# A change to a kernel

A Trainium2 kernel in Tile for eight cores. Each change is traced through the code before it is run; then its result is given, and at the end why.

## The inputs

From the reference program:

~~~python
D_MODEL = 2048
BATCH = 1
SEQ = 256
DEPTH = 2
N_A_LAYERS = DEPTH // 2
N_B_LAYERS = DEPTH - N_A_LAYERS
SSM_GROUP = 16
SSM_GROUPS = D_MODEL // SSM_GROUP
SSM_STATE = 64
SCAN_CHUNK = 128
HEAD_DIM = 128
N_HEADS = D_MODEL // HEAD_DIM
DILATION_CFG = ((128, 1), (512, 4), (2048, 16))
N_GROUPS = len(DILATION_CFG)
ATTN_BLOCK = 128
D_FF = -(-8 * D_MODEL // (3 * 256)) * 256
EPS = 1e-6
kernel_name = 'yoco_s5_dilated_window_hybrid'
_drawn_inputs = setup_float32
def setup_float32(seed: int = 0) -> dict:
    key = jax.random.key(0)
    ks = jax.random.split(key, 24)
    f32 = jnp.float32
    d = D_MODEL
    qkv_w = N_HEADS * HEAD_DIM
    nrm = lambda k, shape, scale: jax.random.normal(k, shape, f32) * scale
    n_idx = jnp.arange(SSM_STATE, dtype=f32)
    x = jax.random.normal(ks[0], (BATCH, SEQ, d), f32)
    mix_norm = 1.0 + nrm(ks[1], (DEPTH, d), 0.02)
    ffn_norm = 1.0 + nrm(ks[2], (DEPTH, d), 0.02)
    ssm_a_re = -0.5 + nrm(ks[3], (N_A_LAYERS, SSM_GROUPS, SSM_STATE), 0.01)
    ssm_a_im = math.pi * n_idx + nrm(ks[4], (N_A_LAYERS, SSM_GROUPS, SSM_STATE), 0.01)
    ssm_log_dt = jax.random.uniform(ks[5], (N_A_LAYERS, SSM_GROUPS), f32, math.log(1e-3), math.log(1e-1))
    ssm_b_re = nrm(ks[6], (N_A_LAYERS, SSM_GROUPS, SSM_STATE, SSM_GROUP), SSM_GROUP ** -0.5)
    ssm_b_im = nrm(ks[7], (N_A_LAYERS, SSM_GROUPS, SSM_STATE, SSM_GROUP), SSM_GROUP ** -0.5)
    ssm_c_re = nrm(ks[8], (N_A_LAYERS, SSM_GROUPS, SSM_GROUP, SSM_STATE), SSM_STATE ** -0.5)
    ssm_c_im = nrm(ks[9], (N_A_LAYERS, SSM_GROUPS, SSM_GROUP, SSM_STATE), SSM_STATE ** -0.5)
    ssm_d = nrm(ks[10], (N_A_LAYERS, d), 1.0)
    w_glu = nrm(ks[11], (N_A_LAYERS, d, 2 * d), d ** -0.5)
    kv_norm = 1.0 + nrm(ks[12], (d,), 0.02)
    w_kv = nrm(ks[13], (d, 2 * qkv_w), d ** -0.5)
    k_norm = 1.0 + nrm(ks[14], (HEAD_DIM,), 0.02)
    w_q = nrm(ks[15], (N_B_LAYERS, d, N_GROUPS * qkv_w), d ** -0.5)
    q_norm = 1.0 + nrm(ks[16], (N_B_LAYERS, N_GROUPS, HEAD_DIM), 0.02)
    w_o = nrm(ks[17], (N_B_LAYERS, qkv_w, d), qkv_w ** -0.5)
    w_gate_up = nrm(ks[18], (DEPTH, d, 2 * D_FF), d ** -0.5)
    w_down = nrm(ks[19], (DEPTH, D_FF, d), D_FF ** -0.5)
    return {'x': x, 'mix_norm': mix_norm, 'ffn_norm': ffn_norm,
            'ssm_a_re': ssm_a_re, 'ssm_a_im': ssm_a_im, 'ssm_log_dt': ssm_log_dt,
            'ssm_b_re': ssm_b_re, 'ssm_b_im': ssm_b_im, 'ssm_c_re': ssm_c_re, 'ssm_c_im': ssm_c_im,
            'ssm_d': ssm_d, 'w_glu': w_glu, 'kv_norm': kv_norm, 'w_kv': w_kv, 'k_norm': k_norm,
            'w_q': w_q, 'q_norm': q_norm, 'w_o': w_o, 'w_gate_up': w_gate_up, 'w_down': w_down}
def setup_float32(seed=0):
    import zlib
    import numpy as np
    out = dict(_drawn_inputs(seed))
    spreads = {}
    factors = {'mix_norm': 5.224,
     'ffn_norm': 2.847,
     'ssm_a_re': 8.0,
     'kv_norm': 6.842,
     'k_norm': 8.0,
     'q_norm': 8.0}
    for name, (base, spread) in spreads.items():
        noise = np.random.default_rng([zlib.crc32(name.encode()), seed]).standard_normal(out[name].shape)
        drawn = base * np.exp(spread * noise) if base else spread * noise
        out[name] = jnp.asarray(drawn.astype(out[name].dtype))
    for name, factor in factors.items():
        out[name] = (out[name] * factor).astype(out[name].dtype)
    return out
def setup_inputs():
    return {k: jnp.asarray(v).astype(jnp.bfloat16) for k, v in setup_float32(0).items()}
~~~

## The kernel

This version passes the check below. Parts that the changes do not touch are left out, as marked.

~~~python
import math
from contextlib import ExitStack
import ml_dtypes
import numpy as np
import concourse.bass as bass
from concourse import mybir
F32 = mybir.dt.float32
BF16 = mybir.dt.bfloat16
F16 = mybir.dt.float16
ACT = mybir.ActivationFunctionType
ALU = mybir.AluOpType
AX = mybir.AxisListType
D = 2048
SEQ = 256
NK = 16
# ... lines 16 to 48 left out
def _consts():
    p = np.arange(128)
    ident = np.eye(128)
# ... lines 52 to 65 left out
    late = np.concatenate([dist] + masks, 1)
# ... lines 67 to 72 left out
def kernel(tc, ins, outs):
    nc = tc.nc
    V, A, P, T, S = nc.vector, nc.scalar, nc.gpsimd, nc.tensor, nc.sync
    out = outs[0]
    es = ExitStack()
    with es:
        misc = es.enter_context(tc.tile_pool(name="misc", bufs=1))
        work = es.enter_context(tc.tile_pool(name="work", bufs=2))
        comm = es.enter_context(tc.tile_pool(name="comm", bufs=1))
        wpool = es.enter_context(tc.tile_pool(name="wpool", bufs=1))
        ps = es.enter_context(tc.tile_pool(name="ps", bufs=1, space=bass.MemoryType.PSUM))
        def mmtile(name):
            return ps.tile([128, 512], F32, name=name, tag="mm", bufs=6)
        def tptile(name, dt=F32):
            return ps.tile([128, 512], dt, name=name, tag="tp", bufs=2)
        I32 = mybir.dt.int32
        def rsqrt(dst, x, n, lazy=False):
# ... lines 90 to 111 left out
        late_d = nc.inline_tensor(late_np, name="c_late")
        slope_d = nc.inline_tensor(_slopes(), name="c_slope")
# ... lines 114 to 116 left out
        are = s5p.tile([8, 128], BF16, name="are")
        aim = s5p.tile([8, 128], BF16, name="aim")
        cst = misc.tile([128, early_np.shape[1]], BF16, name="cst")
        xres_b = misc.tile([128, 2, 256], BF16, name="xres_b")
# ... lines 121 to 126 left out
        A.dma_start(out=ldt_in[:], in_=ins["ssm_log_dt"][0].rearrange("(a b) -> a b", b=2))
        S.dma_start(out=are[:], in_=ins["ssm_a_re"][0].rearrange("(a b) p -> a (b p)", b=2))
        S.dma_start(out=aim[:], in_=ins["ssm_a_im"][0].rearrange("(a b) p -> a (b p)", b=2))
        S.dma_start(out=cst[:], in_=early_d[:, :])
        S.dma_start(out=xres_b[:], in_=ins["x"][0].rearrange("(a p) d -> p a d", p=128))
# ... lines 132 to 137 left out
        S.dma_start(out=x32[:], in_=ins["x"][0].rearrange("(c s) d -> c s d", s=8))
        for ri, nm in enumerate(("re", "im")):
            S.dma_start(out=ct[:, ri], in_=ins["ssm_c_" + nm][0].rearrange("g h p -> h g p"))
        pid = S.partition_id()
        ident = cst[:, 0:128]
# ... lines 143 to 150 left out
        def hold(inst):
            hold_on[0] = inst
        def sync_on(inst, dep):
            tc.add_manual_dep(inst.ins, dep.ins.name, mybir.DependencyInfo(mybir.DependencyClass.Sync, mybir.DependencyReason.DATA), reason="pace")
        def wload(dst, src, depth=0):
            inst = S.dma_start(out=dst, in_=src)
            if hold_on[0] is not None:
                sync_on(inst, hold_on[0])
                hold_on[0] = None
            if depth and len(recent) >= depth:
                sync_on(inst, recent[-depth])
            recent.append(inst)
            return inst
        GQ = 4
        def gu_tiles(l):
            return [[wpool.tile([128, GQ, 2, CHUNKS[c][1]], BF16, name=f"wgu{c}{q}", tag=f"wgu{c}{q}") for q in range(NK // GQ)] for c in range(2)]
        def load_gu_part(ws, l, c, qs, depth=0):
            c0, cn, _ = CHUNKS[c]
            for q in qs:
                for j in range(2):
                    wload(ws[c][q][:, :, j],
                          ins["w_gate_up"][l, q * GQ * 128:(q + 1) * GQ * 128, bass.ds(pid * FFC + (j * FF + c0), cn)].rearrange("(k p) n -> p k n", p=128), depth)
        def load_gu(l):
            ws = gu_tiles(l)
            for c in range(2):
                load_gu_part(ws, l, c, range(4), 3)
            return ws
        def load_dn(pool, l):
            ws = [pool.tile([128, 6, 256], BF16, name=f"wdn{r}", tag=f"wdn{r}") for r in range(8)]
            depth = 3 if l else 0
            wd = [ins["w_down"][l, r * FFC:(r + 1) * FFC, :] for r in range(8)]
            for r, w in enumerate(ws):
                wload(w[:, 0:2], wd[r][0:256].rearrange("(j p) n -> p j n", p=128), depth)
            for r in range(8):
                half = 64 * (r % 2)
                wload(ws[r - r % 2][half:half + 64, 2], wd[r][256:320], depth)
            for r, w in enumerate(ws):
                wload(w[:, 3:6], wd[r][320:704].rearrange("(j p) n -> p j n", p=128), depth)
            return ws
        rows_loads = [
            lambda: S.dma_start(out=rows[0:4, :], in_=ins["mix_norm"].rearrange("l (k p) -> (l k) p", p=128)),
            lambda: S.dma_start(out=rows[4:6, :], in_=ins["kv_norm"].rearrange("(k p) -> k p", p=128)),
            lambda: S.dma_start(out=rows[6:8, :], in_=ins["ssm_d"][0].rearrange("(k p) -> k p", p=128)),
            lambda: S.dma_start(out=rows[8:12, :], in_=ins["ffn_norm"].rearrange("l (k p) -> (l k) p", p=128)),
            lambda: S.dma_start(out=rows[12:13, :], in_=ins["k_norm"].rearrange("(k p) -> k p", p=128)),
            lambda: S.dma_start(out=rows[13:16, :], in_=ins["q_norm"][0]),
        ]
        wglu = wpool.tile([128, NK, 2, 256], BF16, name="wglu", tag="wglu")
        for q in range(4):
            for j in range(2):
                wload(wglu[:, 4 * q:4 * q + 4, j],
                      ins["w_glu"][0, q * 512:(q + 1) * 512, bass.ds(pid * 256 + j * 2048, 256)].rearrange("(k p) n -> p k n", p=128))
                if rows_loads:
                    rows_loads.pop(0)()
        wgu1 = gu_tiles(0)
        load_gu_part(wgu1, 0, 0, range(4))
        load_gu_part(wgu1, 0, 1, (0,))
        gT = [comm.tile([128, 8, 256], F16, name=f"gT{h}", tag=f"gT{h}") for h in range(2)]
        x1T = [comm.tile([128, 8, 258], F16, name=f"x1T{h}", tag=f"x1T{h}") for h in range(2)]
        x2T = [comm.tile([128, 8, 258], F16, name=f"x2T{h}", tag=f"x2T{h}") for h in range(2)]
        ssT = s5p.tile([128, 8, 2], F32, name="ssT")
        nrmT = misc.tile([128, 8, 4], F32, name="nrmT")
        ctx = ExitStack()
        cc = ctx.enter_context(tc.collective(replica_groups=GROUPS, sems=4, shared_outs=[t[:] for t in gT] + [ssT[:], nrmT[:]]))
        sem_i = [0]
        def send(dst, src):
            sem = cc.sems[sem_i[0]]
            sem_i[0] += 1
            n = cc.remote_dma_broadcast_einops(dst[:], src, remote_sem=sem, repeat="R p f -> S p R f")
            cc.wait_inc(sem, n, acquire=[dst[:]])
        hb3 = lambda t: t.rearrange("a (b p) -> a b p", b=2)
        fl = lambda t: t[:].rearrange("p a b c -> p (a b c)")
        NP = 18
        ET = mybir.EngineType
        sched = tc.manual_schedule(engines={ET.DVE, ET.Activation, ET.Pool, ET.PE})
        sched.__enter__()
        hpi = s5p.tile([128, 1], F32, name="hpi")
        P.memset(hpi[:], math.pi / 2)
        St = [s5p.tile([128, 2, 8, 32], F16, name=f"St{h}") for h in range(2)]
        bm = s5p.tile([128, 2, 8, 2, 16], BF16, name="bm")
        P.memset(bm[:], 0.0)
        P.memset(St[0][:], 0.0)
        P.memset(St[1][:], 0.0)
        dt8 = s5p.tile([8, 2], F32, name="dt8")
        A.activation(dt8[:], ldt_in[:], ACT.Exp)
        rf = s5p.tile([8, 4, 128], F32, name="rf")
        dtb = dt8[:].unsqueeze(2).to_broadcast([8, 2, 64])
        P.tensor_scalar(rf[:, 2], are[:], -1e-4, None, ALU.min)
        P.tensor_copy(rf[:, 3], aim[:])
# ... lines 240 to 242 left out
        V.tensor_copy(identf[:], ident[0:8, 0:8])
        ssq = s5p.tile([128, 2], F32, name="ssq")
        junk = s5p.tile([128, 2, 256], BF16, name="junk")
        for h in range(2):
            A.activation(junk[:, h], xres_b[:, h], ACT.Square, accum_out=ssq[:, h:h + 1])
        parA = tptile("parA")
        parB = tptile("parB")
        for i in range(2):
            T.matmul(parA[:, i * 8:(i + 1) * 8], lhsT=rf[:, i], rhs=identf[:], start=True, stop=True)
        for i in range(2):
            T.matmul(parB[:, i * 8:(i + 1) * 8], lhsT=rf[:, 2 + i], rhs=identf[:], start=True, stop=True)
        bk = lambda a: a.unsqueeze(2).to_broadcast([128, NP, 8])
        bg_ = lambda a: a.unsqueeze(1).to_broadcast([128, NP, 8])
# ... lines 256 to 261 left out
        A.activation(mag[:], mk[:], ACT.Exp)
        V.tensor_tensor(a0[:], bk(kc), bg_(parA[:, 8:16]), ALU.mult)
        V.tensor_scalar(a1[:], a0[:], MAGIC, MAGIC, ALU.add, ALU.subtract)
        V.tensor_tensor(arg[:, 0], a0[:], a1[:], ALU.subtract)
        V.scalar_tensor_tensor(arg[:, 1], arg[:, 0], -1.0, arg[:, 0], ALU.mult, ALU.max)
        send(ssT, ssq[:])
# ... lines 268 to 270 left out
        A.copy(lrli[:].rearrange("p a b -> p (a b)"), parB[:, 0:16])
        A.activation(trig[:, 0], arg[:, 0], ACT.Sin, scale=SIN_SCALE)
        A.activation(trig[:, 1], arg[:, 1], ACT.Sin, scale=-SIN_SCALE, bias=hpi[:])
        bg = s5p.tile([128, 2, 8, 16], F16, name="bg")
        for ri in range(2):
            P.tensor_tensor(bg[:, ri], bt[:, ri], gmB[:], ALU.mult)
# ... lines 277 to 279 left out
        def warm(n):
            w = mmtile("warm")
            for _ in range(n):
                T.matmul(w[:], lhsT=ident, rhs=bx[0][:].rearrange("p a b c -> p (a b c)")[:, 0:512], start=True, stop=True)
# ... lines 284 to 388 left out
        R = s5p.tile([128, 32], F32, name="R")
# ... lines 390 to 392 left out
        for ri in range(2):
            for gp in range(8):
                for g2 in range(2):
                    o = (ri * 8 + gp) * 32
                    T.matmul(v_ps[64 * g2:64 * g2 + 64, o:o + 32], lhsT=G[:, ri, gp, 64 * g2:64 * g2 + 64], rhs=U[:, 2 * gp + g2], start=True, stop=True)
        vv = s5p.tile([128, 2, 8, 32], F16, name="vv")
        for h in range(2):
            A.copy(vv[:, :, :, 16 * h:16 * h + 16], v_ps[:].rearrange("p (a g c) -> p a g c", a=2, g=8)[:, :, :, 16 * h:16 * h + 16])
        A.copy(bm[0:64, :, :, 0], bg[0:64])
        A.copy(bm[64:128, :, :, 1], bg[64:128])
        for h in range(2):
            A.activation(dgr[:, h], ident, ACT.Copy, scale=rq[:, h:h + 1])
        uc_ps = [mmtile(f"uc_ps{h}") for h in range(2)]
        uc = s5p.tile([128, 2, 2, 128], F16, name="uc")
        for h in range(2):
            for t in range(2):
                T.matmul(uc_ps[h][:, t * 128:(t + 1) * 128], lhsT=xres_b[:, h, t * 128:(t + 1) * 128], rhs=dgr[:, h], start=True, stop=True)
            A.copy(uc[:, h].rearrange("p t k -> p (t k)"), uc_ps[h][:, 0:256])
        rows_ps = tptile("rows_ps")
        T.matmul(rows_ps[:, 0:16], lhsT=rows[:, :], rhs=ident[0:16, 0:16], start=True, stop=True)
        par = misc.tile([128, 18], F32, name="par")
        A.copy(par[:, 0:16], rows_ps[:, 0:16])
        warm(3)
        sw = lambda a, h: a[:, :, 16 * h:16 * h + 16].unsqueeze(1).to_broadcast([128, 2, 8, 16])
# ... lines 417 to 421 left out
        def rotate_in(h, between=lambda: None):
# ... lines 423 to 426 left out
            V.tensor_tensor(W[h][:, 0], t1[h][:, 0], t2[h][:, 1], ALU.add)
            V.tensor_tensor(W[h][:, 1], t1[h][:, 1], t2[h][:, 0], ALU.subtract)
        def scan(h):
            V.tensor_tensor_scan(fl(Z[h]), fl(rho), fl(W[h]), 0.0, ALU.mult, ALU.add)
        def rotate_out(h):
            V.tensor_tensor(t1[h][:], Z[h][:], sw(rcos, h), ALU.mult)
            V.tensor_tensor(t2[h][:], Z[h][:], sw(rsin, h), ALU.mult)
            V.tensor_tensor(St[h][:, 0, :, 1:17], t1[h][:, 0], t2[h][:, 1], ALU.subtract)
            V.tensor_tensor(St[h][:, 1, :, 1:17], t1[h][:, 1], t2[h][:, 0], ALU.add)
        OC = s5p.tile([128, 2, 8, 16, 9], F16, name="OC")
        ot = [s5p.tile([128, 8, 16, 9], F16, name=f"ot{i}") for i in range(4)]
        qv = lambda i: pc[:, i].unsqueeze(2).to_broadcast([128, 8, 16, 9])
        P.tensor_tensor(ot[3][:], qv(1), cx[0][:], ALU.mult)
        P.tensor_tensor(ot[2][:], qv(0), cx[1][:], ALU.mult)
        V.tensor_tensor(ot[0][:], qv(0), cx[0][:], ALU.mult)
        V.tensor_tensor(ot[1][:], qv(1), cx[1][:], ALU.mult)
        rotate_in(0, lambda: V.tensor_tensor(OC[:, 0], ot[0][:], ot[1][:], ALU.add))
        scan(0)
        V.tensor_tensor(OC[:, 1], ot[2][:], ot[3][:], ALU.subtract)
        rotate_out(0)
        P.tensor_tensor(cz[:], Z[0][:, :, :, 15], mag[:, 8, :].unsqueeze(1).to_broadcast([128, 2, 8]), ALU.mult)
        P.tensor_tensor(par[:, 16:18], par[:, 0:2], par[:, 6:8], ALU.mult)
        diagd = s5p.tile([128, 2, 128], F16, name="diagd")
        for t in range(2):
# ... lines 451 to 457 stand in the diff
            po = 32 * (gp % 4)
            for ri in range(2):
                T.matmul(
                    k_ps[po:po + 32, (gp // 4) * 128:(gp // 4) * 128 + 128],
                    lhsT=bm[:, ri, gp].rearrange("p a b -> p (a b)"), rhs=OC[:, ri, gp, :, 0:8], start=(ri == 0), stop=(ri == 1))
        ksb = s5p.tile([128, 2, 8, 16], F16, name="ksb")
        A.copy(ksb[:].rearrange("p t k h -> p t h k"), k_ps[:, 0:256].rearrange("p (t h k) -> p t h k", t=2, h=16))
        BD = s5p.tile([128, 2, 8, 8, 16], F16, name="BD")
        def make_bd(t, eng):
            eng.tensor_tensor(
                BD[:, t], ksb[:, t].unsqueeze(2).to_broadcast([128, 8, 8, 16]),
                m16.rearrange("p (a b) -> p a b", b=16).unsqueeze(1).to_broadcast([128, 8, 8, 16]), ALU.mult)
# ... lines 470 to 472 left out
        def intra(h):
            y_ps[h] = mmtile(f"y_ps{h}")
            yv = y_ps[h][:, 0:256].rearrange("p (t c s) -> p t c s", t=2, s=8)
            for t in range(2):
                T.matmul(y_ps[h][:, t * 128:(t + 1) * 128], lhsT=diagd[:, t], rhs=uc[:, h, t], start=(t == 0), stop=False, skip_group_check=True)
            for t in range(2):
                uv = uc[:, h, t].rearrange("p (c s) -> p c s", s=8)
                for k in range(8):
                    T.matmul(yv[:, t, :, k:8], lhsT=BD[:, t, k].rearrange("p a b -> p (a b)"), rhs=uv[:, :, 0:8 - k], start=False, stop=False, skip_group_check=True)
        def carry_out(h, evac):
            y2_ps = [tptile(f"y2_ps{h}{g2}") for g2 in range(2)]
            for gp in range(8):
                jj, aa = gp // 2, gp % 2
                for g2 in range(2):
                    for ri in range(2):
                        T.matmul(
# ... lines 489 to 492 left out
            for g2 in range(2):
                src = y2_ps[g2][:, 0:256].rearrange("p (a h t) -> p a h t", a=2, h=16)
                dst = y2[h][:, :, :, g2].rearrange("p t a h -> p a h t")
                evac[g2](dst, src)
        gpay = [work.tile([128, 2, 128], F16, name=f"gpay{h}", tag=f"gpay{h}", bufs=1) for h in range(2)]
        def finish(h):
            yv = y_ps[h][:, 0:256].rearrange("p (t c s) -> p t c s", t=2, s=8)
            for t in range(2):
                for jh in range(2):
                    jj = 2 * t + jh
                    for s in range(8):
                        T.matmul(
                            yv[64 * jh:64 * jh + 64, t, :, s],
                            lhsT=y2[h][:, s].rearrange("p a b h -> p (a b h)"),
                            rhs=ident[:, 32 * jj:32 * jj + 16], start=False, stop=(s == 7 and jh == 1 and t == 1), skip_group_check=True)
            act = A.activation(gpay[h][:].rearrange("p t k -> p (t k)"), y_ps[h][:, 0:256], ACT.Gelu_apprx_tanh, scale=1.0 / YS)
            send(gT[h], gpay[h][:].rearrange("p t k -> p (t k)"))
            hold(act)
            load_gu_part(wgu1, 0, 1, (1 + h,))
        carry_out(0, (A.copy, A.copy))
        intra(0)
        finish(0)
        warm(4)
        rotate_in(1)
        V.tensor_tensor(W[1][:, :, :, 0], W[1][:, :, :, 0], cz[:], ALU.add)
        scan(1)
        rotate_out(1)
# ... lines 520 to 526 stand in the diff
        sched.__exit__(None, None, None)
        ctx.close()
        s5.close()
        hcomm = es.enter_context(tc.tile_pool(name="hcomm", bufs=1, reuse_waits="tile"))
        hT = [[hcomm.tile([128, 8, 384], F16, name=f"hT{h}{c}", tag=f"hT{h}{c}") for c in range(2)] for h in range(2)]
        ctx = ExitStack()
        cc = ctx.enter_context(
            tc.collective(replica_groups=GROUPS, sems=8, shared_outs=[t[:] for t in x1T + x2T + hT[0] + hT[1]])
        )
        sem_i[0] = 0
        late = es.enter_context(tc.tile_pool(name="late", bufs=1, reuse_waits="tile"))
        X1 = misc.tile([128, 2, 256], F32, name="X1", tag="X1")
        X2 = misc.tile([128, 2, 256], F32, name="X2")
        sched = tc.manual_schedule(engines={ET.DVE, ET.Activation, ET.Pool, ET.PE, ET.SP})
        sched.__enter__()
        def emit(mms, inserts=None):
            inserts = inserts or {}
            first = None
            for i, m in enumerate(mms):
                if i in inserts:
                    inserts[i]()
# ... lines 548 to 579 stand in the diff
            t = row_mean(src)
            rr = work.tile([128, 1], F32, name="rs_r", bufs=4)
            rsqrt(rr[:], t[:], 1)
# ... lines 583 to 598 stand in the diff
            ms = []
            for k in range(NK):
                for j, p in enumerate((pg, pu)):
                    ms.append(lambda k=k, j=j, p=p: T.matmul(
                        p[:, 0:cn], lhsT=tok(xT, k), rhs=ws[ci][k // GQ][:, k % GQ, j], start=(k == 0), stop=(k == NK - 1)))
            return (pg, pu), ms
        def gu_post_a(ps_, rr, ci):
            cn = CHUNKS[ci][1]
            pg, pu = ps_
            sg = work.tile([128, 384], F32, name="sg")
            A.activation(sg[:, 0:cn], pg[:, 0:cn], ACT.Silu, scale=rr[:])
            hb = work.tile([128, 384], F16, name="hb")
            V.scalar_tensor_tensor(hb[:, 0:cn], pu[:, 0:cn], rr[:], sg[:, 0:cn], ALU.mult, ALU.mult)
            if ci == 0:
                A.copy(hb[:, 320:384], hb[:, 256:320])
            return hb
        def gu_post_b(hb, ci, dst):
            c0, cn, tiles = CHUNKS[ci]
            tp = tptile("htp")
            hp = work.tile([128, 384], F16, name="hp")
            for j, (o, n) in enumerate(tiles):
                T.matmul(tp[0:n, j * 128:(j + 1) * 128], lhsT=hb[:, o - c0:o - c0 + n], rhs=ident, start=True, stop=True)
            V.tensor_copy(hp[:], tp[:, 0:384])
            send(dst, hp[:])
        def pair_up(hd):
            pr = hd[0][64:128].rearrange("p (a b) n -> p a b n", b=2)
            V.tensor_copy(pr[:, :, 0, 256:384], pr[:, :, 1, 256:384])
        def dn_mm(wdn, hd):
            acc = mmtile("acc")
            order = [(0, r, j) for j in range(2) for r in range(8)] + [(0, r, 2) for r in (0, 2, 4, 6)] + [(1, r, j) for j in range(3) for r in range(8)]
            ms = []
            for i, (ci, r_, j) in enumerate(order):
                ms.append(lambda i=i, ci=ci, r_=r_, j=j: T.matmul(
# ... lines 632 to 647 stand in the diff
                wload(wkv[:, 4 * q:4 * q + 4, j],
                      ins["w_kv"][q * 512:(q + 1) * 512, bass.ds(pid * 256 + j * 2048, 256)].rearrange("(k p) n -> p k n", p=128))
        wq = late.tile([128, NK, 3, 256], BF16, name="wq")
        def load_wq(qs, depth=0):
            for q in qs:
# ... lines 653 to 662 stand in the diff
        h0 = gu_post_a(pa, rA, 0)
        pa, ms = gu_mm(x1T[0], wgu1, 1)
        emit(ms, {12: lambda: gu_post_b(h0, 0, hT[0][0])})
        h1 = gu_post_a(pa, rA, 1)
        rB = row_scale(x1T[1])
        pa, ms = gu_mm(x1T[1], wgu1, 0)
# ... lines 669 to 735 stand in the diff
            for g in range(3):
                for k in range(NK):
                    ms.append(lambda g=g, k=k: T.matmul(
                        pq[:, g * 128:(g + 1) * 128], lhsT=wq[:, k, g, hd * 128:(hd + 1) * 128].bitcast(F16), rhs=tok(x2T[h], k), start=(k == 0), stop=(k == NK - 1)))
            return pq, ms
        def q_post_a(pq):
# ... lines 742 to 749 stand in the diff
            nk = 128 * (h + 1)
            sq_ps = tptile("sq_ps")
            for g in range(3):
                T.matmul(sq_ps[:, g:g + 1], lhsT=sq[:, g * 128:(g + 1) * 128], rhs=ones1, start=True, stop=True)
# ... lines 754 to 763 stand in the diff
                V.scalar_tensor_tensor(s_[:, g], sps[g // 2 if h else 0][:, o:o + nk], qs[:, g:g + 1], biases[h][:, hd * 3 + g], ALU.mult, ALU.add)
            scf = scb[:, hd, 0:3 * nk]
            nm = work.tile([128, 1], F32, name="nm")
            V.tensor_reduce(nm[:], scf, AX.X, ALU.max, negate=True)
            e = late.tile([128, 3, 256], BF16, name="e", bufs=2)
            z = work.tile([128, 1], F32, name="z")
            A.activation(e[:, :, 0:nk], s_, ACT.Exp, bias=nm[:], accum_out=z[:])
            V.reciprocal(z[:], z[:])
            dz = late.tile([128, 128], BF16, name="dz", bufs=2)
            V.tensor_scalar(dz[:], ident, z[:], None, ALU.mult)
            att[h, hd] = (e, dz)
        def probs_mm(h, hd):
            nk = 128 * (h + 1)
            e, dz = att[h, hd]
            ep = tptile("ep")
            for kb_ in range(h + 1):
                for g in range(3):
                    T.matmul(ep[:, kb_ * 128:(kb_ + 1) * 128], lhsT=e[:, g, kb_ * 128:(kb_ + 1) * 128], rhs=dz[:], start=(g == 0), stop=(g == 2))
            et = late.tile([128, 256], BF16, name="et", bufs=2)
            A.copy(et[:, 0:nk], ep[:, 0:nk])
            att[h, hd] = et
        def values_mm(h, hd, ap_):
            et = att[h, hd]
            op = tptile("op")
            for kb_ in range(h + 1):
                T.matmul(op[:, 0:128], lhsT=vt[:, kb_, hd * 128:(hd + 1) * 128], rhs=et[:, kb_ * 128:(kb_ + 1) * 128], start=(kb_ == 0), stop=(kb_ == h))
            V.tensor_copy(ap_[:, hd], op[:, 0:128])
            if hd == 1:
                send(aT[h], ap_[:].rearrange("p a b -> p (a b)"))
        def wo_mm(h):
            acc = mmtile("oacc")
            return acc, [
                lambda k=k: T.matmul(acc[:, 0:256], lhsT=tok(aT[h], k), rhs=wo[:, k], start=(k == 0), stop=(k == NK - 1)) for k in range(NK)]
# ... lines 797 to 847 stand in the diff
        rA = row_scale(x3T[0])
        pa, ms = gu_mm(x3T[0], wgu2, 0)
        emit(ms, {16: lambda: probs_mm(1, 1), 22: lambda: values_mm(1, 1, ap_[1])})
        A.preload_act_table_set("silu_and_others")
        h0 = gu_post_a(pa, rA, 0)
        pa, ms = gu_mm(x3T[0], wgu2, 1)
        oB, mo = wo_mm(1)
# ... lines 855 to 862 stand in the diff
        outT = [comm.tile([128, 8, 256], BF16, name=f"outT{h}", tag=f"x2T{h}") for h in range(2)]
        ctx = ExitStack()
        cc = ctx.enter_context(
            tc.collective(replica_groups=GROUPS, sems=6, shared_outs=[t[:] for t in hT2[0] + hT2[1] + outT])
        )
        sem_i[0] = 0
        h1 = gu_post_a(pa, rA, 1)
        rB = row_scale(x3T[1])
        pa, ms = gu_mm(x3T[1], wgu2, 0)
        emit(ms, {4: lambda: gu_post_b(h0, 0, hT2[0][0]), 14: lambda: gu_post_b(h1, 1, hT2[0][1])})
        h2 = gu_post_a(pa, rB, 0)
        pa, ms = gu_mm(x3T[1], wgu2, 1)
        emit(ms, {12: lambda: gu_post_b(h2, 0, hT2[1][0])})
        h3 = gu_post_a(pa, rB, 1)
        pair_up(hT2[0])
        accA, ms = dn_mm(wdn2, hT2[0])
        emit(ms, {16: lambda: gu_post_b(h3, 1, hT2[1][1])})
        def finish_out(h, acc):
            xo = work.tile([128, 256], BF16, name="xo")
            V.tensor_tensor(xo[:], acc[:, 0:256], X3[:, h], ALU.add)
            send(outT[h], xo[:])
        finish_out(0, accA)
        pair_up(hT2[1])
        accB, ms = dn_mm(wdn2, hT2[1])
        emit(ms)
        finish_out(1, accB)
        for h in range(2):
            S.dma_start(out=out[0, h * 128:(h + 1) * 128, :], in_=outT[h][:].rearrange("p r n -> p (r n)"))
        sched.__exit__(None, None, None)
        ctx.close()
~~~

## The check

Each version is built for the chip and then run in the instruction-level simulator with its race detector on. The run must end, and the outputs must be finite and agree with the reference within bounds. A version can fail by a data race, a semaphore race, a deadlock, NaN or inf, wrong values, a read of memory that it has not written, or a refusal by the build. The simulator fills memory that was never written with NaN and refuses most reads of bytes that still belong to an earlier tile. Tile gives a tile its slot at its first write; tiles of one tag take their slots in the order in which the code first writes them, while other ready work may be reordered; a deadlock over slots is found when the kernel is built.

## Change 1, to the kernel above

~~~diff
--- before.py
+++ after.py
@@ -451,7 +451,7 @@
             P.tensor_scalar(diagd[:, t], ident, par[:, 16 + t:17 + t], YS, ALU.mult, ALU.mult)
         ffn_g = par[:, 8:12]
         gkq = misc.tile([128, 3], F32, name="gkq")
-        P.tensor_scalar(gkq[:], par[:, 13:16], par[:, 12:13], 1.0 / 256, ALU.mult, ALU.mult)
+        P.tensor_scalar(gkq[:], par[:, 13:16], par[:, 12:13], None, ALU.mult)
         P.tensor_copy(St[1][:, :, :, 0], St[0][:, :, :, 16])
         k_ps = tptile("k_ps")
         for gp in range(8):
@@ -520,7 +520,6 @@
         intra(1)
         carry_out(1, (V.tensor_copy, A.copy))
         finish(1)
-        warm(8)
         send(nrmT, par[:, 2:6])
         mixn1 = lambda k: nrmT[:, k // 2, k % 2:k % 2 + 1]
         kvn = lambda k: nrmT[:, k // 2, 2 + k % 2:3 + k % 2]
@@ -548,32 +547,30 @@
                 inst = m()
                 first = first or inst
             return first
-        def exit_a(xt):
+        def exit_a(write, xt):
             xb = work.tile([128, 256], F16, name="xb")
-            V.tensor_copy(xb[:], xt)
+            write(xb[:])
             pay = work.tile([128, 258], F16, name="pay")
             jk = work.tile([128, 256], BF16, name="jk")
-            sums = work.tile([128, 1], F32, name="sums")
-            A.activation(jk[:], xt, ACT.Square, accum_out=sums[:])
-            return xb, pay, sums
+            A.activation(jk[:], xb[:], ACT.Square, accum_out=pay[:, 256:258].bitcast(F32))
+            return xb, pay, lambda: write(xt)
         def exit_b(st, dst, gcols):
-            xb, pay, sums = st
-            hl = pay[:, 256:258].bitcast(BF16)
-            V.tensor_copy(hl[:, 0:1], sums[:])
-            V.tensor_tensor(hl[:, 1:2], sums[:], hl[:, 0:1], ALU.subtract)
-            tp = tptile("xtp")
+            xb, pay, rest = st
+            tps = [tptile("xtp"), mmtile("xtp1")]
             for k in range(2):
-                T.matmul(tp[:, k * 128:(k + 1) * 128], lhsT=xb[:, k * 128:(k + 1) * 128], rhs=ident, start=True, stop=True)
+                T.matmul(tps[k][:, 0:128], lhsT=xb[:, k * 128:(k + 1) * 128], rhs=ident, start=True, stop=True)
             if gcols is None:
-                last = V.tensor_copy(pay[:, 0:256], tp[:, 0:256])
+                A.copy(pay[:, 0:128], tps[0][:, 0:128])
+                last = V.tensor_copy(pay[:, 128:256], tps[1][:, 0:128])
             else:
-                A.activation(pay[:, 0:128], tp[:, 0:128], ACT.Copy, scale=gcols[:, 0:1])
-                last = V.tensor_scalar(pay[:, 128:256], tp[:, 128:256], gcols[:, 1:2], None, ALU.mult)
+                A.activation(pay[:, 0:128], tps[0][:, 0:128], ACT.Copy, scale=gcols[:, 0:1])
+                last = V.tensor_scalar(pay[:, 128:256], tps[1][:, 0:128], gcols[:, 1:2], None, ALU.mult)
             send(dst, pay[:])
+            rest()
             return last
         def row_mean(src):
             t = work.tile([128, 1], F32, name="rs_t", bufs=4)
-            V.tensor_reduce(t[:], src[:, :, 256:258].bitcast(BF16), AX.XY, ALU.add)
+            V.tensor_reduce(t[:], src[:, :, 256:258].bitcast(F32), AX.XY, ALU.add)
             V.tensor_scalar(t[:], t[:], 1.0 / D, EPS, ALU.mult, ALU.add)
             return t
         def row_scale(src):
@@ -583,16 +580,17 @@
             return rr
         tok = lambda src, k: src[:, k // 2, (k % 2) * 128:(k % 2) * 128 + 128]
         def glu_mm(h):
-            pt_ = mmtile("glu")
+            pt_ = [mmtile("glu_a"), mmtile("glu_g")]
             return pt_, [
-                lambda k=k: T.matmul(pt_[:], lhsT=tok(gT[h], k), rhs=wglu[:, k].rearrange("p a b -> p (a b)"), start=(k == 0), stop=(k == NK - 1))
-                for k in range(NK)]
-        def glu_post(h, pt_):
+                lambda k=k, j=j: T.matmul(pt_[j][:, 0:256], lhsT=tok(gT[h], k), rhs=wglu[:, k, j], start=(k == 0), stop=(k == NK - 1))
+                for j in (1, 0) for k in range(NK)]
+        def glu_gate(pt_):
             th = work.tile([128, 256], F32, name="th")
-            A.activation(th[:], pt_[:, 256:512], ACT.Tanh, scale=0.5)
-            V.scalar_tensor_tensor(th[:], th[:], 1.0, pt_[:, 0:256], ALU.add, ALU.mult)
-            V.scalar_tensor_tensor(X1[:, h], th[:], 0.5, xres_b[:, h], ALU.mult, ALU.add)
-            return exit_a(X1[:, h])
+            A.activation(th[:], pt_[1][:, 0:256], ACT.Tanh, scale=0.5)
+            return th
+        def glu_post(h, pt_, th):
+            V.scalar_tensor_tensor(th[:], th[:], 1.0, pt_[0][:, 0:256], ALU.add, ALU.mult)
+            return exit_a(lambda o: V.scalar_tensor_tensor(o, th[:], 0.5, xres_b[:, h], ALU.mult, ALU.add), X1[:, h])
         def gu_mm(xT, ws, ci):
             c0, cn, tiles = CHUNKS[ci]
             pg, pu = mmtile("pg"), mmtile("pu")
@@ -632,16 +630,17 @@
                     acc[:, 0:256], lhsT=hd[ci][:, r_, j * 128:(j + 1) * 128], rhs=wdn[r_][:, ci * 3 + j], start=(i == 0), stop=(i == len(order) - 1)))
             return acc, ms
         pA, ms = glu_mm(0)
-        emit(ms)
-        sA = glu_post(0, pA)
+        th = {}
+        emit(ms, {16: lambda: th.update(a=glu_gate(pA))})
+        sA = glu_post(0, pA, th["a"])
         pB, ms = glu_mm(1)
-        emit(ms, {9: lambda: hold(exit_b(sA, x1T[0], ffn_g[:, 0:2]))})
+        emit(ms, {9: lambda: hold(exit_b(sA, x1T[0], ffn_g[:, 0:2])), 16: lambda: th.update(b=glu_gate(pB))})
         load_gu_part(wgu1, 0, 1, (3,))
         wdn1 = load_dn(late, 0)
-        sB = glu_post(1, pB)
+        sB = glu_post(1, pB, th["b"])
         rA = row_scale(x1T[0])
         pa, ms = gu_mm(x1T[0], wgu1, 0)
-        emit(ms, {16: lambda: exit_b(sB, x1T[1], ffn_g[:, 0:2])})
+        emit(ms, {9: lambda: exit_b(sB, x1T[1], ffn_g[:, 0:2])})
         wkv = wpool.tile([128, NK, 2, 256], BF16, name="wkv", tag="wglu")
         for q in range(4):
             for j in range(2):
@@ -653,10 +652,21 @@
                 for j in range(3):
                     wload(wq[:, 4 * q:4 * q + 4, j],
                           ins["w_q"][0, q * 512:(q + 1) * 512, bass.ds(pid * 256 + j * 2048, 256)].rearrange("(k p) n -> p k n", p=128), depth)
-        load_wq((0, 1), 3)
+        load_wq(range(4), 3)
+        wo = late.tile([128, NK, 256], BF16, name="wo")
+        for q in range(4):
+            wload(wo[:, 4 * q:4 * q + 4], ins["w_o"][0, q * 512:(q + 1) * 512, :].rearrange("(k p) n -> p k n", p=128), 3)
+        lc = comm.tile([128, 4, 384], BF16, name="lc", tag="x1T0")
+        S.dma_start(out=lc[:], in_=late_d[:, :].rearrange("p (a b) -> p a b", a=4))
+        sl6 = late.tile([128, 6], F32, name="sl6")
+        S.dma_start(out=sl6[:], in_=slope_d[bass.ds(pid, 1), :].to_broadcast([128, 6]))
         def scale_kv(ks):
             for k in ks:
-                V.tensor_scalar(wkv[:, k].rearrange("p a b -> p (a b)").bitcast(F16), wkv[:, k].rearrange("p a b -> p (a b)"), kvn(k), None, ALU.mult)
+                w = wkv[:, k].rearrange("p a b -> p (a b)")
+                if k % 2:
+                    A.activation(w.bitcast(F16), w, ACT.Copy, scale=kvn(k))
+                else:
+                    V.tensor_scalar(w.bitcast(F16), w, kvn(k), None, ALU.mult)
         def scale_q(ks):
             for k in ks:
                 V.tensor_scalar(wq[:, k].rearrange("p a b -> p (a b)").bitcast(F16), wq[:, k].rearrange("p a b -> p (a b)"), mixn1(k), None, ALU.mult)
@@ -669,67 +679,77 @@
         emit(ms, {12: lambda: gu_post_b(h1, 1, hT[0][1])})
         h2 = gu_post_a(pa, rB, 0)
         pa, ms = gu_mm(x1T[1], wgu1, 1)
-        emit(ms, {12: lambda: gu_post_b(h2, 0, hT[1][0])})
+        def mid():
+            gu_post_b(h2, 0, hT[1][0])
+            scale_kv(range(8, 16))
+        scale_kv(range(0, 8))
+        emit(ms, {12: mid})
         h3 = gu_post_a(pa, rB, 1)
         pair_up(hT[0])
         acc, ms = dn_mm(wdn1, hT[0])
-        emit(ms, {16: lambda: gu_post_b(h3, 1, hT[1][1])})
-        scale_kv(range(0, 16))
-        V.tensor_tensor(X2[:, 0], acc[:, 0:256], X1[:, 0], ALU.add)
-        sA = exit_a(X2[:, 0])
+        def mid():
+            gu_post_b(h3, 1, hT[1][1])
+            scale_q(range(4, 11))
+        scale_q(range(0, 4))
+        emit(ms, {16: mid})
+        sA = exit_a(lambda o: V.tensor_tensor(o, acc[:, 0:256], X1[:, 0], ALU.add), X2[:, 0])
         pair_up(hT[1])
-        acc, ms = dn_mm(wdn1, hT[1])
-        emit(ms, {16: lambda: hold(exit_b(sA, x2T[0], None))})
-        load_wq((2, 3))
-        wo = late.tile([128, NK, 256], BF16, name="wo")
-        for q in range(4):
-            wload(wo[:, 4 * q:4 * q + 4], ins["w_o"][0, q * 512:(q + 1) * 512, :].rearrange("(k p) n -> p k n", p=128))
-        sl6 = late.tile([128, 6], F32, name="sl6")
-        S.dma_start(out=sl6[:], in_=slope_d[bass.ds(pid, 1), :].to_broadcast([128, 6]))
-        scale_q(range(0, 8))
-        V.tensor_tensor(X2[:, 1], acc[:, 0:256], X1[:, 1], ALU.add)
-        sB = exit_a(X2[:, 1])
-        kT = misc.tile([128, 2, 256], F16, name="kT")
+        acc_b, ms = dn_mm(wdn1, hT[1])
+        nsl6 = late.tile([128, 6], F32, name="nsl6")
+        biases = [hcomm.tile([128, 6, 128 * (h + 1)], F32, name=f"bias{h}", tag=f"hT0{h}") for h in range(2)]
+        def make_bias(h, b0, b1):
+            for i in range(6):
+                V.scalar_tensor_tensor(biases[h][:, i], lc[:, 0, b0:b1], nsl6[:, i:i + 1], lc[:, 1 + i % 3, b0:b1], ALU.mult, ALU.add)
+        def mid():
+            hold(exit_b(sA, x2T[0], None))
+            scale_q(range(11, 16))
+            V.tensor_scalar(nsl6[:], sl6[:], -1.0, None, ALU.mult)
+            make_bias(0, 0, 128)
+        emit(ms, {10: mid})
+        wgu2 = gu_tiles(1)
+        load_gu_part(wgu2, 1, 0, (0, 1), 3)
+        sB = exit_a(lambda o: V.tensor_tensor(o, acc_b[:, 0:256], X1[:, 1], ALU.add), X2[:, 1])
+        kT = misc.tile([128, 2, 3, 256], F16, name="kT")
         vt = misc.tile([128, 2, 256], F16, name="vt")
-        def inv_sqrt(dst, src, scale, bias, extra):
-            A.activation(dst, src, ACT.Ln, scale=scale, bias=bias)
-            A.activation(dst, dst, ACT.Exp, scale=-0.5, bias=extra)
         epsc = late.tile([128, 1], F32, name="epsc")
         P.memset(epsc[:], EPS)
-        zero = late.tile([128, 1], F32, name="zero")
-        P.memset(zero[:], 0.0)
         qlog = late.tile([128, 1], F32, name="qlog")
         P.memset(qlog[:], math.log(256 * 128.0 ** -0.5))
         def scales(h):
-            r2 = late.tile([128, 1], F32, name=f"r2{h}")
+            sc = late.tile([128, 4], F32, name=f"sc{h}")
             t = row_mean(x2T[h])
-            inv_sqrt(r2[:], t[:], 1.0, zero[:], zero[:])
-            rsq = late.tile([128, 1], F32, name=f"rsq{h}")
-            V.tensor_scalar(rsq[:], r2[:], r2[:], 1.0 / 128, ALU.mult, ALU.mult)
-            return r2, rsq
+            A.activation(sc[:, 0:1], t[:], ACT.Ln)
+            A.activation(sc[:, 1:2], sc[:, 0:1], ACT.Exp, scale=-1.0)
+            V.tensor_scalar(sc[:, 2:3], sc[:, 0:1], -0.5, qlog[:], ALU.mult, ALU.add)
+            V.tensor_scalar(sc[:, 0:1], sc[:, 0:1], -0.5, None, ALU.mult)
+            V.tensor_scalar(sc[:, 1:2], sc[:, 1:2], 1.0 / 128, None, ALU.mult)
+            A.activation(sc[:, 3:4], sc[:, 0:1], ACT.Exp)
+            return sc
+        def inv_sqrt(dst, src, sc, extra):
+            A.activation(dst, src, ACT.Ln, scale=sc[:, 1:2], bias=epsc[:])
+            A.activation(dst, dst, ACT.Exp, scale=-0.5, bias=extra)
         def kv_mm(h):
             pk = mmtile("pk")
             return pk, [
                 lambda k=k: T.matmul(pk[:], lhsT=tok(x2T[h], k), rhs=wkv[:, k].rearrange("p a b -> p (a b)").bitcast(F16), start=(k == 0), stop=(k == NK - 1))
                 for k in range(NK)]
         def kv_post_a(h, pk, sc):
-            r2, rsq = sc
             sk = work.tile([128, 2], F32, name="sk")
             jk2 = late.tile([128, 128], BF16, name="jk2", bufs=1)
             for hd in range(2):
                 A.activation(jk2[:], pk[:, hd * 128:(hd + 1) * 128], ACT.Square, accum_out=sk[:, hd:hd + 1])
-            inv_sqrt(sk[:], sk[:], rsq[:], epsc[:], zero[:])
-            V.tensor_scalar(sk[:], sk[:], r2[:], None, ALU.mult)
+            inv_sqrt(sk[:], sk[:], sc, sc[:, 0:1])
             kb = late.tile([128, 256], F16, name="kb", bufs=1)
             for hd in range(2):
                 V.tensor_scalar(kb[:, hd * 128:(hd + 1) * 128], pk[:, hd * 128:(hd + 1) * 128], sk[:, hd:hd + 1], None, ALU.mult)
-            A.activation(vt[:, h], pk[:, 256:512], ACT.Copy, scale=r2[:])
+            A.activation(vt[:, h], pk[:, 256:512], ACT.Copy, scale=sc[:, 3:4])
             return kb
         def kv_post_b(h, kb):
             tp = tptile("ktp")
             for hd in range(2):
                 T.matmul(tp[:, hd * 128:(hd + 1) * 128], lhsT=kb[:, hd * 128:(hd + 1) * 128], rhs=ident, start=True, stop=True)
-            A.copy(kT[:, :, h * 128:(h + 1) * 128], tp[:, 0:256].rearrange("p (a b) -> p a b", a=2))
+            for g in range(3):
+                A.activation(kT[:, :, g, h * 128:(h + 1) * 128], tp[:, 0:256].rearrange("p (a b) -> p a b", a=2), ACT.Copy, scale=gkq[:, g:g + 1])
         def q_mm(h, hd):
             pq = mmtile("pq")
             ms = []
@@ -742,8 +762,7 @@
             sq = late.tile([128, 384], BF16, name="sq", bufs=1)
             A.activation(sq[:], pq[:, 0:384], ACT.Square)
             q_ = late.tile([128, 3, 128], F16, name="qT", bufs=2)
-            for g in range(3):
-                V.tensor_scalar(q_[:, g], pq[:, g * 128:(g + 1) * 128], gkq[:, g:g + 1], None, ALU.mult)
+            V.tensor_scalar(q_[:].rearrange("p a b -> p (a b)"), pq[:, 0:384], 1.0 / 256, None, ALU.mult)
             return q_, sq
         att = {}
         def scores_mm(h, hd, q_, sq, sc):
@@ -754,10 +773,9 @@
             sps = [mmtile("sp") for _ in range(1 + h)]
             for g in range(3):
                 o = (g % 2) * nk if h else g * nk
-                T.matmul(sps[g // 2 if h else 0][:, o:o + nk], lhsT=q_[:, g], rhs=kT[:, hd, 0:nk], start=True, stop=True)
+                T.matmul(sps[g // 2 if h else 0][:, o:o + nk], lhsT=q_[:, g], rhs=kT[:, hd, g, 0:nk], start=True, stop=True)
             qs = work.tile([128, 3], F32, name="qs")
-            inv_sqrt(qs[:], sq_ps[:, 0:3], sc[1][:], epsc[:], qlog[:])
-            V.tensor_scalar(qs[:], qs[:], sc[0][:], None, ALU.mult)
+            inv_sqrt(qs[:], sq_ps[:, 0:3], sc, sc[:, 2:3])
             s_ = scb[:, hd, 0:3 * nk].rearrange("p (a b) -> p a b", a=3)
             for g in range(3):
                 o = (g % 2) * nk if h else g * nk
@@ -797,51 +815,39 @@
         A.preload_act_table_set("natural_log_exp_and_others")
         scA = scales(0)
         pkA, ms = kv_mm(0)
-        emit(ms, {8: lambda: exit_b(sB, x2T[1], None)})
+        emit(ms, {4: lambda: hold(exit_b(sB, x2T[1], None))})
+        load_gu_part(wgu2, 1, 0, (2, 3), 3)
+        load_gu_part(wgu2, 1, 1, range(4), 3)
+        make_bias(1, 128, 384)
         ctx.close()
-        lc = hcomm.tile([128, 4, 384], BF16, name="lc", tag="hT10")
-        S.dma_start(out=lc[:], in_=late_d[:, :].rearrange("p (a b) -> p a b", a=4))
-        biases = [hcomm.tile([128, 6, 128 * (h + 1)], F32, name=f"bias{h}", tag=f"hT0{h}") for h in range(2)]
         scb = hcomm.tile([128, 2, 768], F32, name="scb", tag="hT11")
-        nsl6 = late.tile([128, 6], F32, name="nsl6")
-        def make_bias(h, b0, b1):
-            for i in range(6):
-                V.scalar_tensor_tensor(biases[h][:, i], lc[:, 0, b0:b1], nsl6[:, i:i + 1], lc[:, 1 + i % 3, b0:b1], ALU.mult, ALU.add)
-        wgu2 = load_gu(1)
-        wdn2 = load_dn(late, 1)
         aT = [comm.tile([128, 8, 256], F16, name=f"aT{h}", tag=f"gT{h}") for h in range(2)]
         x3T = [comm.tile([128, 8, 258], F16, name=f"x3T{h}", tag=f"x1T{h}") for h in range(2)]
         ctx = ExitStack()
         cc = ctx.enter_context(tc.collective(replica_groups=GROUPS, sems=4, shared_outs=[t[:] for t in aT + x3T]))
         sem_i[0] = 0
         X3 = misc.tile([128, 2, 256], F32, name="X3", tag="X1")
-        scale_q(range(8, 16))
         kbA = kv_post_a(0, pkA, scA)
-        V.tensor_scalar(nsl6[:], sl6[:], -1.0, None, ALU.mult)
-        make_bias(0, 0, 128)
         ap_ = [late.tile([128, 2, 128], F16, name="apay", bufs=2) for h in range(2)]
         pq, ms = q_mm(0, 0)
         emit(ms, {38: lambda: kv_post_b(0, kbA)})
         qA0 = q_post_a(pq)
+        scB = scales(1)
         pq, ms = q_mm(0, 1)
-        emit(ms, {20: lambda: scores_mm(0, 0, *qA0, scA)})
+        emit(ms, {18: lambda: scores_mm(0, 0, *qA0, scA)})
         qA1 = q_post_a(pq)
-        scB = scales(1)
         pkB, ms = kv_mm(1)
-        emit(ms, {5: lambda: scores_mm(0, 1, *qA1, scA), 8: lambda: probs_mm(0, 0), 12: lambda: values_mm(0, 0, ap_[0])})
+        emit(ms, {4: lambda: scores_mm(0, 1, *qA1, scA), 6: lambda: probs_mm(0, 0), 10: lambda: values_mm(0, 0, ap_[0])})
         kbB = kv_post_a(1, pkB, scB)
         pq, ms = q_mm(1, 0)
-        def tail_a():
-            values_mm(0, 1, ap_[0])
-            make_bias(1, 128, 384)
-        emit(ms, {14: lambda: probs_mm(0, 1), 26: tail_a, 40: lambda: kv_post_b(1, kbB)})
+        emit(ms, {8: lambda: probs_mm(0, 1), 18: lambda: values_mm(0, 1, ap_[0]), 40: lambda: kv_post_b(1, kbB)})
         qB0 = q_post_a(pq)
         oA, ms = wo_mm(0)
         emit(ms, {8: lambda: scores_mm(1, 0, *qB0, scB)})
-        V.tensor_tensor(X3[:, 0], oA[:, 0:256], X2[:, 0], ALU.add)
-        s3A = exit_a(X3[:, 0])
+        s3A = exit_a(lambda o: V.tensor_tensor(o, oA[:, 0:256], X2[:, 0], ALU.add), X3[:, 0])
         pq, ms = q_mm(1, 1)
-        emit(ms, {22: lambda: exit_b(s3A, x3T[0], ffn_g[:, 2:4]), 40: lambda: probs_mm(1, 0)})
+        emit(ms, {18: lambda: hold(exit_b(s3A, x3T[0], ffn_g[:, 2:4])), 40: lambda: probs_mm(1, 0)})
+        wdn2 = load_dn(late, 1)
         qB1 = q_post_a(pq)
         values_mm(1, 0, ap_[1])
         scores_mm(1, 1, *qB1, scB)
@@ -855,8 +861,7 @@
         st = {}
         def out_b():
             emit(mo)
-            V.tensor_tensor(X3[:, 1], oB[:, 0:256], X2[:, 1], ALU.add)
-            st["s3"] = exit_a(X3[:, 1])
+            st["s3"] = exit_a(lambda o: V.tensor_tensor(o, oB[:, 0:256], X2[:, 1], ALU.add), X3[:, 1])
         emit(ms, {8: out_b, 20: lambda: exit_b(st["s3"], x3T[1], ffn_g[:, 2:4])})
         ctx.close()
         hT2 = [[hcomm.tile([128, 8, 384], F16, name=f"h2T{h}{c}", tag=f"hT{h}{c}") for c in range(2)] for h in range(2)]
~~~

### Trace

1. Hunks in order.
   - `gkq` loses its 1/256, and `warm(8)` goes.
   - `exit_a`/`exit_b` take a `write` closure, put the F32 sum of squares into `pay[:, 256:258]`, use a second transpose bank (`mmtile("xtp1")`), and defer the F32 residual through `rest()`. `row_mean` reads F32.
   - GLU is split over two banks, gate half first.
   - `wq`, `wo`, `lc` and `sl6` load earlier; `lc` moves from tag `hT10` to comm tag `x1T0`.
   - `scale_kv` alternates ACT and DVE; the `scale_q` calls are spread out.
   - `biases` (tags `hT00`, `hT01`) are built before `ctx.close()`.
   - `wgu2` loads are split and `wdn2` moves later.
   - `kT` gains a group axis. `scales`/`inv_sqrt` are rewritten around `sc[128,4]`. Attention insert indices shift.

2. Is the payload sum legal and complete? In `pay[128,258]` F16, column 256 is byte 512, a multiple of 4, so `bitcast(F32)` gives one aligned [128,1]. In `src[:, :, 256:258]` the row is 516 bytes = 129 words, so offsets 512, 1028, ..., 4124 are all multiples of 4. ACT writes the sum and columns 0:128, DVE writes 128:256, and `send(dst, pay[:])` comes after all three. All 258 columns are written. `row_mean` adds 8 F32 values into F32. The squares now come from the F16-rounded `xb`, a relative change near 1e-3 per element that averages out.

3. Do the deferred writes read live operands?
   - GLU: `rest` re-evaluates from `th` (a `glu_post` parameter) and `xres_b`. `th` has two buffers and two tiles in all, so nothing recycles it.
   - X2: the lambda binds `acc` late, but the second block is named `acc_b`, so `acc` is not rebound before `exit_b(sA, x2T[0], None)` runs at insert 10. `acc_b`, `oA` and `oB` are likewise not rebound before their `rest()`.
   - `X1[:, 0]` and `X1[:, 1]` are written in the two `exit_b` calls before the X2 lambdas read them.
   - `X3` shares tag `X1`. Its first write is now `rest()` of `s3A`, after the last X1 read, `rest()` of the second X2 half in `kv_mm(0)`. `X2[:, 0]` is written before the `oA` lambda reads it. Data order holds.

4. Does the gate see its full sum? The list is `for j in (1, 0) for k`, so matmuls 0..15 are the gate and `emit` runs insert 16 before matmul 16. `glu_gate` then reads a finished group, while PE goes on in `pt_[0]`, another bank. Each group starts at k=0 and stops at k=15.

5. Can tag `mm`, six slots, jam?
   - GLU 2: `a1, g1` are freed by `glu_post`; then `g2, xtp1, a2`.
   - Second down projection: `acc, acc_b, xtp1`.
   - `kv_mm(0)`: `acc_b, pk, xtp1`.
   - `q_mm(1,1)`: `oA`, two `sp`, `pq`, `xtp1`, five.
   - Gate/up with `out_b`: `pg, pu, oB, xtp1`, plus the earlier pair until `gu_post_a` has read it.

   Every freeing reader precedes in program order the write that could block, so PE never waits on something behind itself. Tag `tp` falls to one per `exit_b`, as its other half is in `mm`.

6. `lc` is the hard one. Its first write, `S.dma_start(out=lc[:], ...)`, precedes in the text `gu_mm(x1T[0], wgu1, 1)`, which still reads `x1T[0]`, the tenant of `x1T0`. Does SP then block PE? The DMA waits for that matmul block. The block needs `wgu1` chunk 1, parts 0, 1, 2 and 3, all queued on SP before `lc`, and `x1T[0]`, received already. Insert 12, `gu_post_b(h0, ...)`, needs only ACT and DVE results. Nothing PE wants there lies behind `lc` on SP, so the wait ends. The first consumer, `make_bias(0, ...)` at insert 10 of the second down projection, comes far later. `lc` is 4·384·2 = 3072 bytes in a 4128-byte slot.

7. Does the open collective forbid it? `x1T[0]`, `hT[0][0]` and `hT[0][1]` are `shared_outs`, reused before `ctx.close()`. Each receives one broadcast, and `cc.wait_inc(sem, n, acquire=[dst[:]])` precedes the local reads; the new writes follow those reads. No later remote write of this collective aims at them. Whether closing the collective counts as an access to its outputs is builder behaviour that the printed lines and the Trainium skill do not say. Next, `x3T[0]` shares `x1T0`; the last `lc` read, `make_bias(1, 128, 384)`, stands before the collective that declares `x3T`. Bias tiles are 3072 and 6144 bytes in slots of 6144, and their old tenants were last read by `dn_mm(wdn1, hT[0])`.

8. Weights. `scale_q` covers 0..3, 4..10 and 11..15, each k once, and `wq` is fully queued before `lc`. `scale_kv` covers 0..7 and 8..15. The ACT branch writes F16 over BF16 of the same width, element by element, with a [128,1] scale, which the Trainium skill's ScalarE page allows as a pointer operand. `wgu2` has chunk 0 parts (0,1) and (2,3) and chunk 1 parts 0..3: complete. Its old tenants and `wdn1` are finished before the reloads, and each `hold` names an instruction traced earlier.

9. Attention arithmetic. With t the mean, `sc0 = ln t`, `sc1 = 1/t`, `sc2 = -0.5·ln t + qlog`, then `sc0 = -0.5·ln t`, `sc1 = 1/(128t)`, `sc3 = t^-0.5`. `sc2` reads `sc0` before it is overwritten. `inv_sqrt` with bias `sc0` gives the former product with `r2`; with `sc2` it gives the former `qs`. Without a bias, `Exp` has an earlier instance in `dt8`. `epsc` and `qlog` are set by Pool before use.
   The factor `gkq` leaves q and enters k: both have head dimension on partitions, so the product is unchanged, and 1/256 stays on q. F16 k reaches about 64 times a few, well in range. `kT[:, hd, g, 0:nk]` is written for all three g by `kv_post_b`, at insert 38 of `q_mm(0,0)` and 40 of `q_mm(1,0)`, before scores for h=0 and h=1.

10. `scales(1)` earlier makes DVE wait for `x2T[1]`, which every core sends in `kv_mm(0)`: no cycle between cores. `sq`, with one buffer, is read by `scores_mm(0,0)` at insert 18 before the next `q_post_a`. `probs_mm` and `values_mm` keep their order after the scores. Space grows by 2048 bytes for `kT`, with small tiles removed; the total cannot be formed here.

11. Weighing: no definite fault. The riskiest access is the `lc` DMA into `x1T0` inside the open collective. The slot rule closes it, with `gu_mm(x1T[0], wgu1, 1)` as the last read; a build deadlock is the remaining possibility, and a small space overrun the next. The forecast is a pass.

Verdict before the run: it passes the check (chance of passing: 80 in 100).

### Result

The version produced NaN or inf.

~~~text
concourse.bass_interp.WorkerFailure: Worker process crashed during simulation: 1 (exit code 1), 3 (exit code 1), 5 (exit code 1), 7 (exit code 1), 8 (exit code 1)
Worker 1 raised bass_rust.NonfiniteError: pay_758 has 3 nan elements, 0.009084302325581396%
(The other workers' errors are in this exception's `raised`, and on stderr.)
~~~

## Trying a fix

The message counts 3 NaN in `pay_758`. A `pay` tile has 128·258 = 33024 elements, and 3/33024 is the printed 0.009084 percent. The tile is F16, but the change lets `accum_out=pay[:, 256:258].bitcast(F32)` put one F32 sum across two elements per row. The low half holds arbitrary mantissa bits; read as F16, about one pattern in 32 has an all-ones exponent, about four in 128 rows. A few NaN per payload are therefore expected, though the sums are finite. Step 2 checked only alignment and coverage. As long as `send(dst, pay[:])` reads these columns as F16, the repair must supply two halves that are finite as F16. The former BF16 head and remainder do so: for ordinary sums their exponents never fill F16's five bits. `exit_a`, `exit_b` and `row_mean` serve every such payload, so all uses are mended.

~~~diff
--- before.py
+++ after.py
@@ -553,8 +553,12 @@
             pay = work.tile([128, 258], F16, name="pay")
             jk = work.tile([128, 256], BF16, name="jk")
-            A.activation(jk[:], xb[:], ACT.Square, accum_out=pay[:, 256:258].bitcast(F32))
-            return xb, pay, lambda: write(xt)
+            sums = work.tile([128, 1], F32, name="sums")
+            A.activation(jk[:], xb[:], ACT.Square, accum_out=sums[:])
+            return xb, pay, sums, lambda: write(xt)
         def exit_b(st, dst, gcols):
-            xb, pay, rest = st
+            xb, pay, sums, rest = st
+            hl = pay[:, 256:258].bitcast(BF16)
+            V.tensor_copy(hl[:, 0:1], sums[:])
+            V.tensor_tensor(hl[:, 1:2], sums[:], hl[:, 0:1], ALU.subtract)
             tps = [tptile("xtp"), mmtile("xtp1")]
             for k in range(2):
@@ -571,5 +575,5 @@
         def row_mean(src):
             t = work.tile([128, 1], F32, name="rs_t", bufs=4)
-            V.tensor_reduce(t[:], src[:, :, 256:258].bitcast(F32), AX.XY, ALU.add)
+            V.tensor_reduce(t[:], src[:, :, 256:258].bitcast(BF16), AX.XY, ALU.add)
             V.tensor_scalar(t[:], t[:], 1.0 / D, EPS, ALU.mult, ALU.add)
             return t
~~~

Both tail elements are BF16 numbers far below the range that F16 reads as NaN, and `row_mean` adds all sixteen into F32, as the passing kernel did. The new `sums` tile costs two small buffers that the kernel had before. The two DVE writes precede the send and wait only for the square. The build already succeeded; what remains is a race or wrong values in the later stages, which the early stop may have hidden. Chance of passing: 86 in 100.

The patched version passed the check.

The pass confirms that two halves finite as F16 remove the NaN and that none of the later stages fails the check; it was not run on a chip. The patch satisfies the finite check rather than curing a fault of the chip, and it gives up the F32 payload: two DVE writes return and the sum is rounded. Sending the sums apart, as `send(ssT, ssq[:])` does, would need more semaphores than `sems=8`. "Step 2 checked only alignment and coverage" is false: it also checked write order and rounding. "wait only for the square" is not complete: the first of the two DVE writes is also the first write of `pay` and waits for its slot, and the second reads what the first wrote.

## Why change 1 failed

The deciding rule, drawn from the message's count and the run: the read by `send(dst, pay[:])` is tested for nonfinite values in its operand's dtype, F16. Before the change, `hl` protected these columns with two BF16 numbers.

On a chip only the checker objects: source and destination share a dtype, so the copy does not cast, and `row_mean` reads the bytes back as F32.

The trace in hindsight. Step 2 went wrong. It visited the right place, asked about alignment, write order, rounding and whether "All 258 columns are written", and then closed. It never asked under which dtype `send(dst, pay[:])` reads columns 256 and 257.

The printed code showed it: `pay = work.tile([128, 258], F16, name="pay")` is sent without a cast of view, while the check demands finite values. The removed lines were the hint: `hl = pay[:, 256:258].bitcast(BF16)` and two DVE instructions kept both halfwords finite as F16. Step 1 listed the replacement, but no step asked what that split had protected. The patched version restores it.

Step 11 therefore ranked the `lc` reuse as the riskiest access, which is not what failed; the patched version keeps that reuse and passes. Step 5 has a slip without effect on the result: tag `tp` does not fall to one tile per `exit_b`, because the earlier `tp = tptile("xtp")` was already one; only tag `mm` gains a tile. It also says that `glu_post` frees `g1`, but the gate bank is last read by the `Tanh` in `glu_gate`.

To carry over. When a change packs F32 bits into a 16-bit tile through `bitcast`, check the dtype under which each later instruction, a DMA included, reads those bytes: a low halfword of F32 is a NaN pattern in F16 about once in 32, and the simulator's finite check sees it.
